# A change to a kernel

A Trainium2 kernel in raw Bass. Each change is traced through the code before it is run; then its result is given, and at the end why.

## The inputs

From the reference program:

~~~python
D_MODEL = 1024
BATCH = 1
SEQ = 256
DEPTH = 1
SSD_INNER = D_MODEL
SSD_HEAD_DIM = 64
SSD_HEADS = SSD_INNER // SSD_HEAD_DIM
SSD_GROUPS = 4
SSD_STATE = 128
SSD_CHUNK = 128
SSD_CONV = 4
SSD_BC = SSD_GROUPS * SSD_STATE
SSD_CONV_CH = SSD_INNER + 2 * SSD_BC
DT_MIN = 0.001
DT_MAX = 0.1
ATT_HEAD_DIM = 64
ATT_HEADS = D_MODEL // 128
ATT_INNER = ATT_HEADS * ATT_HEAD_DIM
Q_BLOCK = 128
N_GROUPS = 4
EXPERTS_PER_GROUP = 4
N_EXPERTS = N_GROUPS * EXPERTS_PER_GROUP
TOP_K = 2
EXPERT_FF = D_MODEL // 2
IN_SIZES = (SSD_INNER, SSD_CONV_CH, SSD_HEADS, ATT_INNER, ATT_INNER, ATT_INNER, ATT_HEADS, D_MODEL, D_MODEL)
N_IN = sum(IN_SIZES)
N_MOD = 6
DEEPNORM_ALPHA = (2 * DEPTH) ** 0.25
DEEPNORM_BETA = (8 * DEPTH) ** -0.25
LN_EPS = 1e-5
DEPTH_2 = 2
HEAD_DIM = 64
ROPE_THETA = 10000.0
NORM_EPS = 1e-6
QUERY_BLOCK = 128
N_MEM = 256
SWA_HEADS = 8
SWA_KV_HEADS = 2
SWA_WINDOW = 128
NSA_HEADS = 8
NSA_KV_GROUPS = 2
NSA_CMP_BLOCK = 32
NSA_CMP_STRIDE = 16
NSA_SEL_BLOCK = 64
def setup_inputs(seed=0):
    out = dict(first_inputs(seed))
    for name, value in second_inputs(seed + 1).items():
        if name != "x":
            out[name + "_2"] = value
    return out
def setup_inputs(seed=0):
    import zlib
    import numpy as np
    out = dict(_drawn_inputs(seed))
    spreads = {}
    factors = {'b_mod': 3.553,
     'conv_b': 5.441,
     'd_skip': 3.688,
     'ssd_norm_w': 4.55,
     'b_router_group': 6.046,
     'b_router_expert': 8.0,
     'swa_sinks_2': 3.651,
     'nsa_pe_k_2': 8.0,
     'mla_q_norm_2': 3.851,
     'norm_xattn_2': 3.464}
    for name, (base, spread) in spreads.items():
        noise = np.random.default_rng([zlib.crc32(name.encode()), seed]).standard_normal(out[name].shape)
        drawn = base * np.exp(spread * noise) if base else spread * noise
        out[name] = jnp.asarray(drawn.astype(out[name].dtype))
    for name, factor in factors.items():
        out[name] = (out[name] * factor).astype(out[name].dtype)
    return out
~~~

## The kernel

This version passes the check below. Parts that the changes do not touch are left out, as marked.

~~~python
from contextlib import ExitStack
import numpy as np
import concourse.bass as bass
from concourse import mybir
F32 = mybir.dt.float32
F32R = mybir.dt.float32r
I32 = mybir.dt.int32
ALU = mybir.AluOpType
ACT = mybir.ActivationFunctionType
AX_X = mybir.AxisListType.X
P = 128
SEQ = 256
TB = SEQ // P
D = 1024
KD = D // P
HALF = 512
LN_EPS = 1e-5
# ... lines 18 to 34 left out
ALPHA = float(2.0 ** 0.25)
LAYERS = 2
HEADS, HD = 8, 64
# ... lines 38 to 40 left out
MLA_Q, MLA_KV, MLA_QK, MLA_ROPE = 384, 256, 96, 32
XH, XD = 4, 128
# ... lines 43 to 48 left out
IN_ORDERS = ([1, 0, 2, 3, 4, 5], [0, 1, 2, 4, 3, 5])
# ... lines 50 to 52 left out
G_MIX, G_XATTN, G_MEM, G_FFN, G_QN, G_KVN, G_PEK, G_PEV, G_END = (
    int(v) for v in np.cumsum([0, KD, KD, KD, KD, MLA_Q // P, MLA_KV // P, 16, 16]))
class Bank:
    def __init__(self, ap, full, free, given=0):
        self.ap, self.full, self.free, self.given = ap, full, free, given
        self.start, self.per, self.uses, self.total = {}, {}, {}, given
    def begin(self, part, per_round):
        self.part, self.start[part], self.per[part], self.uses[part] = part, self.total, per_round, {}
    def turn(self, name, rnd=0):
# ... lines 62 to 69 left out
    def nth(self, part, name, rnd=0):
        return self.start[part] + rnd * self.per[part] + self.uses[part][rnd if part == "layer" else 0].index(name) + 1
class Steps:
    def __init__(self, eng, sem):
        self.eng, self.sem, self.base, self.n, self.rnd, self.per = eng, sem, 0, 0, 0, 0
    def begin(self, rnd, per):
        self.n, self.rnd, self.per = 0, rnd, per
    def done(self, ins):
        ins.then_inc(self.sem, 1)
        self.n += 1
    def settle(self):
        self.eng.wait_ge(self.sem, self.base + self.rnd * self.per + self.n)
# ... lines 82 to 84 left out
        self.n, self.rnd, self.per = 0, 0, 0
class Named:
    def __init__(self, sem, **parts):
        self.sem, self.parts, self.start, total = sem, {}, {}, 0
        for part, (rounds, names) in parts.items():
# ... lines 90 to 92 left out
    def at(self, part, name, rnd=0):
        names = self.parts[part]
        if isinstance(names, tuple):
            return self.start[part] + rnd * len(names[0]) + names[rnd].index(name) + 1
        return self.start[part] + rnd * len(names) + names.index(name) + 1
# ... lines 98 to 104 left out
LAYER_CHUNKS = ([f"in{i}" for i in IN_ORDERS[0]] + ["g0", "qb", "kvb", "g1", "g2", "cmp", "g3", "g4", "g5"]
# ... lines 106 to 121 left out
    done = sum(GATE_PARTS_AT[:n])
# ... lines 123 to 150 left out
    place, at, landed = {}, 0, [0] * SLOTS
    for part, (rounds, names) in PARTS.items():
# ... lines 153 to 165 left out
def two_blocks(nc, t, out):
    with ExitStack() as ctx, nc.allow_non_contiguous_dma(reason="small vectors turned onto partitions"):
        def sb(name, shape, dt=F32):
            return ctx.enter_context(nc.sbuf_tensor(name, shape, dt))
        def sem(name):
            return ctx.enter_context(nc.semaphore(name))
        ring_at = -(-nc.sbuf_base // 32) * 32
        ring = sb("ring", [P, SLOTS, SLOT])
        x_rows = sb("x_rows", [P, TB, D])
# ... lines 175 to 177 left out
        h_t = sb("h_t", [P, KD, SEQ])
        ident = sb("ident", [P, P])
# ... lines 180 to 209 left out
        bn = sb("bn", [P, TB, 2, 6])
        mean_var = sb("mean_var", [P, TB, 2])
        square_sum = sb("square_sum", [P, TB])
        var_in = sb("var_in", [P, TB])
        rstd = sb("rstd", [P, TB])
        g_col = sb("g_col", [P, G_END])
# ... lines 216 to 233 left out
        def view(at, *shape):
            n = int(np.prod(shape))
            assert at + n <= ARENA, (at, shape)
            v = arena[:, at:at + n]
            if len(shape) == 2:
                v = v.rearrange("p (a b) -> p a b", b=shape[1])
            elif len(shape) == 3:
                v = v.rearrange("p (a b c) -> p a b c", b=shape[1], c=shape[2])
            return v
        GATES_AT = 12 * D + CONV_TILES * (SEQ + CONV_K - 1) + TB * D
        at = 0
        mod = view(at, 6, D)
# ... lines 246 to 255 left out
        pair_y = view(at + 2 * D, 1, D)
        expert_t = view(at + 3 * D, 2, HALF)
        hid_t = view(at + 4 * D, KF, P)
        place = view(at + 4 * D + 512, TB, PICKS)
        gate_of = view(at + 4 * D + 768, TB, PICKS)
# ... lines 261 to 266 stand in the diff
        xbc_pad = view(at, CONV_TILES, PAD)
        conv_tanh = view(at, CONV_TILES, SEQ)
        decay = view(at, TB * SSD_GROUPS, SSD_R, P)
        ln_rows = view(at, 4, D)
# ... lines 271 to 273 left out
        resid = view(at, TB, D)
# ... lines 275 to 293 left out
        at = 0
# ... lines 295 to 331 left out
        at = S_AT + 3072
# ... lines 333 to 338 left out
        QT_AT, LAT_AT = TB * PW + TB * 3 * D + 2816, TB * PW + TB * 3 * D + 2816 + 8192
# ... lines 340 to 345 left out
        for rnd in range(LAYERS):
# ... lines 347 to 353 left out
        mix_high, mix_low = view_r("mix_high", LAT_AT + KD * SEQ, KD, SEQ), first_low
# ... lines 355 to 365 left out
        S, PT = bank("s", 2, 2), bank("p", 4, 2)
        O, X = bank("o", 6, 1), bank("x", 7, 1)
# ... lines 368 to 378 left out
        M0, M1, MO, MX = (Bank(b.ap, sem(f"expert_{n}_full"), sem(f"expert_{n}_free"), given)
# ... lines 380 to 394 left out
        high_ready = Named(sem("high_ready"), first=(1, FIRST_SPLIT), layer=(LAYERS, SPLITS))
        low_ready = Named(sem("low_ready"), first=(1, FIRST_SPLIT), layer=(LAYERS, SPLITS))
        x_high = Named(sem("x_high"), layer=(LAYERS, SPLIT_X))
# ... lines 398 to 402 left out
        pick_ready, pick_g_ready = sem("pick_ready"), sem("pick_g_ready")
        expert_tanhed = sem("expert_tanhed")
# ... lines 405 to 411 stand in the diff
        gy_ready = sem("gy_ready")
        rows = Named(sem("rows_ready"), first=(1, ["h_left", "h_right", "gy", "mg", "h2"]),
                     layer=(LAYERS, ["swa", "nsa", "twice", "lat", "mk", "blk", "hcv", "ob", "mem", "merged", "xattn", "ffn"]))
        masked = Named(sem("scores_masked"), first=(1, [step_tag(s) for s in FOX_STEPS]), layer=(LAYERS, [step_tag(s) for s in LAYER_STEPS]))
        probs = Named(sem("probs_ready"), first=(1, [step_tag(s) for s in FOX_STEPS]), layer=(LAYERS, [step_tag(s) for s in LAYER_STEPS]))
        in_layer, in_mem = sem("in_layer"), sem("in_mem")
        mod_parts = sem("mod_parts")
        g_col_ready, last_used = sem("g_col_ready"), sem("last_used")
# ... lines 420 to 423 left out
        def chunk(eng, part, name, rnd=0):
# ... lines 425 to 433 left out
        def _(pe):
# ... lines 435 to 445 left out
            def turned(part, tag, n, rnd=0, first=None):
                for r in range(max(0, n - 2) if first is None else first, n):
                    b = (X, O)[r % 2]
                    pe.wait_ge(b.free, b.nth(part, f"{tag}{r}", rnd))
# ... lines 450 to 650 left out
            for c in range(TB):
# ... lines 652 to 658 left out
                ins.then_inc(PT.full, 1)
# ... lines 660 to 695 left out
            def gather(q, name="taken"):
                pe.wait_ge(pick_ready, q + 1)
                for j, b in enumerate((MO, MX)):
                    claim(b, name, q - 1)
                    for i in range(4):
                        k = 4 * j + i
                        for tb in range(TB):
# ... lines 703 to 720 stand in the diff
            n_pairs = pe.value_load(rounds_i[0:1, 1:2], min_val=PAIRS, max_val=PAIRS * ROUNDS)
            gather(0, "taken")
            for b in EXPERT_BANKS:
                b.end(1)
            for b, n in ((M0, 2), (M1, 2), (MO, 2), (MX, 2)):
                b.begin("moe", n)
            for b in (MO, MX):
                pe.wait_ge(b.free, b.nth("start", "taken"))
            with pe.Fori(0, n_pairs) as q:
# ... lines 730 to 732 left out
                for b in (MO, MX):
# ... lines 734 to 747 left out
                pe.wait_ge(M1.free, M1.nth("moe", "up", q))
# ... lines 749 to 758 left out
                pe.wait_ge(M0.free, M0.nth("moe", "hid", q))
# ... lines 760 to 767 left out
            for y in (MO, MX):
                pe.wait_ge(y.free, n_pairs * 2 + 2)
            pe.wait_ge(M1.free, n_pairs * 2 + M1.given)
            scatter(stop=True)
            end()
            def gain_columns(l):
                claim(X, "g_col", l)
                pe.wait_ge(in_layer, 16 * 11 * (l + 1))
                pe.transpose(X.ap[:, 0:G_END], stage[0:G_END, :], ident[0:G_END, 0:G_END]).then_inc(X.full, 1)
            def mix_rows(l, r):
                if l == 0:
# ... lines 779 to 784 stand in the diff
                    for tb in range(TB):
                        ins = pe.transpose(b.ap[:, i * SEQ + tb * P:i * SEQ + (tb + 1) * P], x_rows[:, tb, (2 * r + i) * P:(2 * r + i + 1) * P], ident[:, :])
                ins.then_inc(b.full, 1)
            begin("layer")
            for l in range(LAYERS):
# ... lines 790 to 793 left out
                for at_i, i in enumerate(IN_ORDERS[l]):
                    name, n = f"in{i}", IN_AT[i + 1] - IN_AT[i]
                    w = split_chunk(name, KD, n, l)
                    if at_i:
                        product_rows("layer", name, name, (mix_high, mix_low), w, KD, 0, n, l)
                        continue
                    for kh in range(2):
                        for j, b in enumerate((X, O)):
                            pe.wait_ge(b.free, b.nth("layer", f"mix{2 * kh + j}", l))
                        for tb, b in enumerate(banks_of("layer", name)):
                            if kh == 0:
                                claim(b, name, l)
                            for k in range(kh * KD // 2, (kh + 1) * KD // 2):
                                for i_p, (x, a) in enumerate(passes((mix_high, mix_low), w)):
                                    ins = pe.matmul(b.ap[:, 0:n], x[:, k, tb * P:(tb + 1) * P], a[:, k, 0:n],
                                                    start=k == 0 and i_p == 0, stop=k == KD - 1 and i_p == 2)
                            if kh == 1:
                                ins.then_inc(b.full, 1)
                            elif tb == 0:
                                for r in range(2, 4):
                                    mix_rows(l, r)
# ... lines 815 to 820 stand in the diff
                turned("layer", "lat", 3, l)
                n = HEADS * MLA_QK
# ... lines 823 to 830 left out
                pe.wait_ge(rows.sem, rows.at("layer", "twice", l))
                turn_rows("nsc", [pair(kc_twice, 0, i) for i in range(4)], l)
                pe.wait_ge(rows.sem, rows.at("layer", "swa", l))
# ... lines 834 to 861 left out
                def mixer_turn(n):
# ... lines 863 to 866 left out
                    pe.wait_ge(probs.sem, probs.at("layer", step_tag(step), l))
                    claim(PT, step_tag(step), l)
                    pe.transpose(PT.ap[:, 0:P], scores[:, n % 2, 0, 0:P], ident[:, :]).then_inc(PT.full, 1)
                def mixer_output(n):
                    step = MIXER_STEPS[n]
                    if step[0] == "cmp":
                        claim(O, step_tag(step), l)
                        pe.wait_ge(PT.free, PT.nth("layer", step_tag(step), l))
# ... lines 875 to 882 left out
                pe.wait_ge(rows.sem, rows.at("layer", "nsa", l))
# ... lines 884 to 895 left out
                        pe.wait_ge(rows.sem, rows.at("layer", "mk", l))
# ... lines 897 to 904 left out
                        pe.wait_ge(rows.sem, rows.at("layer", "blk", l))
# ... lines 906 to 912 left out
                        pe.wait_ge(rows.sem, rows.at("layer", "hcv", l))
# ... lines 914 to 923 left out
                        pe.wait_ge(rows.sem, rows.at("layer", "ob", l))
# ... lines 925 to 936 left out
                pe.wait_ge(rows.sem, rows.at("layer", "mem", l))
# ... lines 938 to 945 left out
                    pe.wait_ge(rows.sem, rows.at("layer", "merged", l))
# ... lines 947 to 955 left out
                pe.wait_ge(rows.sem, rows.at("layer", "xattn", l))
# ... lines 957 to 967 left out
                pe.wait_ge(rows.sem, rows.at("layer", "ffn", l))
# ... lines 969 to 1004 left out
        def _(sync):
            last = [None] * SLOTS
            def sources(part, name, rnd):
                def cols(w, lo, n):
# ... lines 1009 to 1076 left out
            sync.wait_ge(MX.full, MX.given)
# ... lines 1078 to 1085 left out
                        load_pair(p, again * PAIRS + p)
            for s in range(SLOTS):
                where, count = done_with[PAIR_CHUNKS[s]]
# ... lines 1089 to 1097 stand in the diff
            sync.wait_ge(out_ready, 1)
            sync.dma_start(out[0].rearrange("(b p) n -> p b n", p=P), h_rows[:, :, :]).then_inc(stored, 16)
            sync.wait_ge(stored, 16)
        @block.gpsimd
        def _(pool):
            st = Steps(pool, pool_steps)
            st.done(pool.memset(ident[:, :], 0.0))
# ... lines 1105 to 1131 left out
            pool.sem_inc(consts, 1)
            def root(part, name, rnd=0, dst=rstd):
                pool.wait_ge(var_ready.sem, var_ready.at(part, name, rnd))
                pool.tensor_tensor(dst[:, :], var_in[:, :], half_power[:, :], ALU.pow).then_inc(rstd_ready.sem, 1)
# ... lines 1136 to 1149 left out
        def _(act):
            st = Steps(act, act_steps)
            act.wait_ge(in_c, 16)
            act.activation(c_act[:, :], c_col[:, :], ACT.Tanh, scale=0.5).then_inc(c_tanh, 1)
# ... lines 1154 to 1158 left out
            act.dma_start(x_rows[:, :, :], t["x"][0].rearrange("(b p) n -> p b n", p=P)).then_inc(in_x, 16)
# ... lines 1160 to 1165 left out
            def copy_turned(part, tag, n, dst, rnd=0, size=P):
                for r in range(n):
# ... lines 1168 to 1170 left out
                    act.activation(d, b.ap[0:size, 0:d.shape[1] * SEQ].rearrange("p (k n) -> p k n", n=SEQ), ACT.Copy).then_inc(b.free, 1)
            def take(part, name, dst, func=ACT.Copy, scale=1.0, rnd=0, only=range(2)):
                for i in only:
# ... lines 1174 to 1181 left out
                    act.activation(d, src, func, scale=scale if isinstance(scale, float) else scale[:, i:i + 1]).then_inc(b.free, 1)
# ... lines 1183 to 1185 left out
            def make_high(name, rnd, *free, part="layer"):
                slot, count, per = PLACE[part, name]
                act.wait_ge(landed[slot], count + rnd * per)
                for where, value in free:
# ... lines 1190 to 1195 stand in the diff
                    if i == 0:
                        act.wait_ge(b.full, b.nth("layer", f"{tag}{k // 2}", rnd))
                    if gains is not None:
                        ins = act.activation(dst[:, k, :], b.ap[:, i * SEQ:(i + 1) * SEQ], ACT.Copy, scale=gains[:, k:k + 1])
                    elif i == 1:
                        ins = act.activation(dst[:, k - 1:k + 1, :], b.ap[:, :].rearrange("p (k n) -> p k n", n=SEQ), ACT.Copy)
# ... lines 1202 to 1213 left out
            def attention(part, steps, rnd=0, filler=None, between={}):
                exp_step(part, steps[0], rnd)
                for n, step in enumerate(steps):
# ... lines 1217 to 1221 left out
                    act.wait_ge(PT.full, PT.nth(part, step_tag(step), rnd))
                    act.activation(probs_t[:, 0:nh, 0:kb, :], PT.ap[:, :].rearrange("p (i b n) -> p i b n", i=4, b=2)[:, 0:nh, 0:kb, :], ACT.Copy)\
                        .then_inc(PT.free, 1)
# ... lines 1225 to 1233 left out
            make_high("xbc1", 0, (rows.sem, rows.at("first", "h_right")), part="first")
# ... lines 1235 to 1239 left out
            act.activation(sp[:, 1], sp[:, 1], ACT.Exp, scale=-1.0).then_inc(sp_exp, 1)
# ... lines 1241 to 1263 left out
            def take_gate_half(name, tb):
                b, i = G[tb], int(name[2:])
                act.wait_ge(b.full, b.nth("first", name))
                act.activation(gate_ssd[:, tb, i * HALF:(i + 1) * HALF], b.ap[:, :], ACT.Tanh, scale=0.5).then_inc(b.free, 1)
# ... lines 1268 to 1273 left out
            act.activation(b_rows[:, :, :], O.ap[:, :].rearrange("p (g n) -> p g n", n=SSD_N), ACT.Copy).then_inc(O.free, 1)
# ... lines 1275 to 1279 left out
            act.activation(states[:, :, :], S.ap[:, :].rearrange("p (g n) -> p g n", n=SSD_R * SSD_P), ACT.Copy).then_inc(S.free, 1)
# ... lines 1281 to 1284 left out
            for i, name in enumerate(["ln1_g", "ln1_b", "ln2_g", "ln2_b"]):
                act.dma_start(ln_rows[:, i, :], t[name].broadcast_to([P, D])).then_inc(in_ln, 16)
            for i in (6, 7):
                b = mod_bank(i)
                act.wait_ge(b.full, b.nth("first", MOD_CHUNKS[i]))
                act.activation(mod_cols(i), b.ap[:, :], ACT.Copy).then_inc(b.free, 1)
# ... lines 1291 to 1305 left out
            def take_tokens(at_q):
                for j, b in enumerate((MO, MX)):
                    act.wait_ge(b.full, at_q)
                    act.activation(taken_t[:, 4 * j:4 * j + 4, :], b.ap[:, :].rearrange("p (k n) -> p k n", n=P), ACT.Copy).then_inc(b.free, 1)
            act.wait_ge(rounds_ready, 1)
            n_pairs = act.value_load(rounds_i[0:1, 1:2], min_val=PAIRS, max_val=PAIRS * ROUNDS)
            take_tokens(MO.nth("start", "taken"))
            with act.Fori(0, n_pairs) as q:
                act.wait_ge(M0.full, M0.nth("moe", "gate", q))
                act.activation(expert_t[:, 0, :], M0.ap[:, :], ACT.Tanh, scale=0.5).then_inc(expert_tanhed, 1)
# ... lines 1316 to 1339 stand in the diff
                act.wait_ge(rstd_ready.sem, rstd_ready.at("layer", "mix", l))
                def take_in(i):
                    if i in PAIRED:
                        take("layer", f"in{i}", lambda tb: proj[:, tb, IN_AT[i]:IN_AT[i + 1]].rearrange("p (r f d) -> p f r d", f=2, d=HD),
                             scale=mix_scale[:, 0, :], rnd=l)
                    else:
                        take("layer", f"in{i}", lambda tb: proj[:, tb, IN_AT[i]:IN_AT[i + 1]], scale=mix_scale[:, 0, :], rnd=l)
                for at_i, i in enumerate(IN_ORDERS[l]):
                    take_in(i)
                    if 1 <= at_i < 4:
                        make_high(f"in{IN_ORDERS[l][at_i + 2]}", l, done(f"in{(0, 2, IN_ORDERS[l][3])[at_i - 1]}"))
# ... lines 1351 to 1353 left out
                act.wait_ge(var_ready.sem, var_ready.at("layer", "qn", l))
                square_rows("layer", "kvn", lambda tb: proj[:, tb, C_KV:C_KR], lambda tb: lat[:, tb, MLA_Q:], l)
                act.activation(branch_g[:, :, :], proj[:, :, C_BG:C_QA], ACT.Tanh, scale=0.5).then_inc(bg_tanhed, 1)
                def take_gate(name):
                    i = int(name[1:])
                    act.wait_ge(mix_half, l + 1)
# ... lines 1360 to 1374 left out
                def mixer_exp(n):
# ... lines 1376 to 1379 left out
                    act.wait_ge(masked.sem, masked.at("layer", step_tag(step), l))
                    act.activation(scores[:, n % 2, 0, 0:P], scores[:, n % 2, 0, 0:P], ACT.Exp, scale=-1.0).then_inc(probs.sem, 1)
                mixer_exp(0)
                for n, step in enumerate(MIXER_STEPS):
                    if n + 1 < len(MIXER_STEPS):
                        mixer_exp(n + 1)
                    act.wait_ge(PT.full, PT.nth("layer", step_tag(step), l))
                    if step[0] == "cmp":
                        act.activation(probs_t[:, 0, 0, :], PT.ap[:, 0:P], ACT.Copy).then_inc(PT.free, 1)
                    else:
                        kb = keys_of(step) // P
                        act.activation(probs_t[:, :, 0:kb, :], PT.ap[:, :].rearrange("p (i b n) -> p i b n", i=4, b=2)[:, :, 0:kb, :], ACT.Copy)\
                            .then_inc(PT.free, 1)
# ... lines 1393 to 1395 left out
                    if n == AT_CMPH:
                        act.wait_ge(X.full, X.nth("layer", "cmph", l))
                        act.activation(cmp_h[:, 0:2].rearrange("p v g n -> p (v g n)"), X.ap[0:HD, 0:4 * CMP], ACT.Tanh, scale=0.5).then_inc(cmp_tanhed, 1)
# ... lines 1399 to 1440 left out
                def hidden_high(c):
                    act.wait_ge(G1.free, G1.nth("layer", f"gu{c}", l))
                    act.activation(ff_high[:, 2 * c:2 * c + 2, :], ff_t[:, 2 * c:2 * c + 2, :], ACT.Copy).then_inc(ff_high_ready, 1)
                for c in range(KFF // 2):
                    act.wait_ge(G0.full, G0.nth("layer", f"gu{c}", l))
                    act.activation(ff_tmp[:, c % 2, :], G0.ap[:, :], ACT.Tanh, scale=0.5).then_inc(gate_tanhed, 1)
                    make_high(SPLIT[SPLIT.index(f"gu{c}") + 2], l, done(f"gu{c}"))
# ... lines 1448 to 1450 left out
                for c in range(4):
                    if c == 3 and l + 1 < LAYERS:
                        make_high("in0", l + 1, (ff_used, l * 5 + 2))
                    make_high(f"fd{c + 2}", l, (ff_used, l * 5 + c + 1))
# ... lines 1455 to 1460 stand in the diff
        @block.vector
        def _(dve):
            st = Steps(dve, dve_steps)
            def over(v, n):
                return v.unsqueeze(2).broadcast_to([v.shape[0], v.shape[1], n])
            def across(v, n):
                return v.unsqueeze(1).broadcast_to([v.shape[0], n, v.shape[1]])
            def gain_turned(part, tag, tiles, dst, gains, rnd=0):
                for r in range((tiles + 1) // 2):
                    b, n = (X, O)[r % 2], min(2, tiles - 2 * r)
# ... lines 1471 to 1483 stand in the diff
                    elif i == 1:
                        ins = dve.tensor_tensor(dst[:, k - 1:k + 1, :], b.ap[:, :].rearrange("p (k n) -> p k n", n=SEQ),
                                                high[:, k - 1:k + 1, :].bitcast(F32), ALU.subtract)
                    if i == 1:
                        ins.then_inc(b.free, 1)
            def make_low(name, part="layer", rnd=0):
                n, slot = chunk_size(name), PLACE[part, name][0]
                dve.wait_ge(high_ready.sem, high_ready.at(part, *in_round(name, rnd)))
                dve.tensor_tensor(ring_r[:, slot, 0:n], ring[:, slot, 0:n], high_of(name, rnd)[:, 0:n].bitcast(F32), ALU.subtract).then_inc(low_ready.sem, 1)
            def rms_rows(part, name, n, eps, src, dst, rnd=0):
                dve.wait_ge(squares.sem, squares.at(part, name, rnd))
                dve.tensor_scalar(var_in[:, :], square_sum[:, :], 1.0 / n, eps, ALU.mult, ALU.add).then_inc(var_ready.sem, 1)
                dve.wait_ge(rstd_ready.sem, rstd_ready.at(part, name, rnd))
                for tb in range(TB):
                    ins = dve.tensor_scalar(dst(tb), src(tb), rstd[:, tb:tb + 1], None, ALU.mult)
                return ins
            def layer_norm(part, name, src, dst):
                for tb in range(TB):
                    for half in range(2):
                        st.done(dve.bn_stats(bn[:, tb, half, :], src[:, tb, half * HALF:(half + 1) * HALF]))
# ... lines 1504 to 1507 left out
                dve.tensor_scalar(var_in[:, :], mean_var[:, :, 1], LN_EPS, None, ALU.add).then_inc(var_ready.sem, 1)
            def layer_norm_end(part, name, src, dst):
                dve.wait_ge(rstd_ready.sem, rstd_ready.at(part, name))
# ... lines 1511 to 1513 left out
            def scale_shift(v, scale, shift):
                st.done(dve.tensor_tensor(v, v, across(scale, TB), ALU.mult))
                st.settle()
                return dve.tensor_tensor(v, v, across(shift, TB), ALU.add)
            def mask_step(part, step, rnd=0):
# ... lines 1519 to 1521 left out
                scale = {"mla": MLA_QK, "x": XD}.get(kind, HD) ** -0.5
# ... lines 1523 to 1617 left out
            for half, name in enumerate(("h_left", "h_right")):
                cols = slice(half * HALF, (half + 1) * HALF)
# ... lines 1620 to 1751 left out
            dve.tensor_tensor(dt_a[:, 4], X.ap[:, 32:64].rearrange("p (t h) -> p t h", t=TB), dt_a[:, 2], ALU.subtract).then_inc(X.free, 1)
            for r in range(4):
# ... lines 1754 to 1759 left out
                dve.tensor_tensor(xdt[:, tb, hs, :], src, over(dt_a[:, 0, tb, hs], SSD_P), ALU.mult).then_inc(b.free, 1)
# ... lines 1761 to 1763 left out
            dve.tensor_tensor(x_end[:, :, :], xdt[:, 0], over(dt_a[:, 4, 0, :], SSD_P), ALU.mult).then_inc(xdt_ready, 1)
            dve.wait_ge(S.full, S.nth("first", "cb"))
            dve.tensor_copy(cb[:, :, :], S.ap[:, :].rearrange("p (c n) -> p c n", n=P)).then_inc(S.free, 1)
            for i in range(TB * SSD_GROUPS):
# ... lines 1768 to 1770 left out
                dve.tensor_tensor(decay[:, i], b.ap[:, :].rearrange("p (r n) -> p r n", n=P),
                                  over(dt_a[:, 2, c, g * SSD_R:(g + 1) * SSD_R], P), ALU.subtract).then_inc(b.free, 1)
# ... lines 1773 to 1780 left out
            for c in range(TB):
                dve.wait_ge(PT.full, PT.nth("first", f"yd{c}"))
                dve.tensor_tensor(ssd_y[:, c, :], PT.ap[:, :], ssd_y[:, c, :], ALU.add).then_inc(PT.free, 1)
            dve.wait_ge(S.full, S.nth("first", "yo"))
            dve.tensor_tensor(xs[:, 0], S.ap[:, :].rearrange("p (h d) -> p h d", d=SSD_P), over(dt_a[:, 3, 1, :], SSD_P), ALU.mult).then_inc(S.free, 1)
            dve.wait_ge(S.free, S.nth("first", "yo"))
            dve.wait_ge(PT.free, PT.nth("first", "yd1"))
# ... lines 1788 to 1790 left out
            rms_rows("first", "gy", D, LN_EPS, lambda tb: ssd_y[:, tb, :], lambda tb: ssd_y[:, tb, :]).then_inc(rows.sem, 1)
# ... lines 1792 to 1794 left out
            for i in range(2):
                for tb, b in enumerate(G):
                    cols = slice(i * HALF, (i + 1) * HALF)
                    dve.wait_ge(b.full, b.nth("first", f"so{i}"))
                    dve.scalar_tensor_tensor(gate_ssd[:, tb, cols], gate_ssd[:, tb, cols], 1.0, b.ap[:, :], ALU.add, ALU.mult).then_inc(b.free, 1)
# ... lines 1800 to 1804 left out
            add_modulation(11)
            def residual_norm(part, name, gain, shift):
# ... lines 1807 to 1820 stand in the diff
                st.done(dve.tensor_scalar(sink_neg[:, :], sink_neg[:, :], -1.0, None, ALU.mult))
# ... lines 1822 to 1827 stand in the diff
                dve.sem_inc(g_col_ready, 1)
            for i in range(2):
                for tb, b in enumerate(G):
                    cols = slice(i * HALF, (i + 1) * HALF)
                    dve.wait_ge(b.full, b.nth("first", f"o{i}"))
                    dve.scalar_tensor_tensor(resid[:, tb, cols], b.ap[:, :], 0.5, mod[:, 2, cols], ALU.mult, ALU.mult).then_inc(b.free, 1)
            for b in G:
                dve.wait_ge(b.free, b.nth("first", "o1"))
            for b in EXPERT_BANKS:
                dve.sem_inc(b.full, b.given)
                dve.sem_inc(b.free, b.given)
            dve.wait_ge(in_ln, 16 * 4)
            st.done(residual_norm("first", "ln1", ln_rows[:, 0, :], ln_rows[:, 1, :]))
# ... lines 1841 to 1845 left out
            scale_shift(h_rows[:, :, :], mod[:, 4, :], mod[:, 3, :]).then_inc(rows.sem, 1)
# ... lines 1847 to 1866 left out
            dve.tensor_tensor(small(0), rt[:, :, 0:N_GROUPS], over(one(2), N_GROUPS), ALU.subtract).then_inc(route_in, 1)
# ... lines 1868 to 1877 left out
            dve.tensor_tensor(one(12), one(11), one(10), ALU.subtract).then_inc(route_in, 1)
# ... lines 1879 to 1883 left out
            dve.sem_inc(picked_ready, 1)
# ... lines 1885 to 1891 left out
            do(dve.tensor_tensor(small(18), small(13), over(one(16), PER_GROUP), ALU.mult))
            do(dve.tensor_tensor(small(19), small(15), over(one(17), PER_GROUP), ALU.mult))
            do(dve.tensor_tensor(small(18), small(18), small(19), ALU.add))
# ... lines 1895 to 1900 stand in the diff
            st.done(dve.memset(gate_of[:, :, PICKS - 2:], 0.0))
            st.settle()
# ... lines 1903 to 1905 left out
            dve.sem_inc(sums_cleared, 1)
# ... lines 1907 to 1910 left out
            dve.sem_inc(X.free, 1)
# ... lines 1912 to 1920 left out
            dve.sem_inc(rounds_ready, 1)
# ... lines 1922 to 1934 left out
            dve.wait_ge(MX.full, MX.nth("start", "taken"))
            with dve.Fori(0, n_pairs) as q:
                dve.wait_ge(MX.full, q * 2 + 1)
# ... lines 1938 to 1940 left out
                dve.wait_ge(M0.free, M0.nth("moe", "gate", q))
                dve.wait_ge(M1.full, M1.nth("moe", "up", q))
                dve.tensor_tensor(expert_t[:, 0, :], expert_t[:, 1, :], M1.ap[:, :], ALU.mult).then_inc(M1.free, 1)
                dve.wait_ge(M0.full, M0.nth("moe", "hid", q))
# ... lines 1945 to 1971 stand in the diff
                    at_t, made = 0, []
                    for dst, src, tb in pieces:
# ... lines 1974 to 1980 left out
                    for dst, src, tb in pieces:
                        for i in range(2):
                            part = slice(i * half, (i + 1) * half)
# ... lines 1984 to 1996 left out
                for b in G:
                    dve.wait_ge(b.free, b.nth("layer", f"in{IN_ORDERS[l][4]}", l))
                dve.wait_ge(rows.sem, rows.at("layer", "swa", l))
# ... lines 2000 to 2007 left out
                rms_rows("layer", "kvn", MLA_KV, RMS_EPS, lambda tb: proj[:, tb, C_KV:C_KR], lambda tb: lat[:, tb, MLA_Q:], l).then_inc(rows.sem, 1)
# ... lines 2009 to 2015 left out
                dve.wait_ge(rows.sem, rows.at("layer", "nsa", l))
# ... lines 2017 to 2074 left out
                    dve.wait_ge(probs.sem, probs.at("layer", step_tag(step), l))
# ... lines 2076 to 2151 left out
                        rms_rows("layer", "mem", D, RMS_EPS, lambda tb: mem_rows[:, tb, :], lambda tb: mem_rows[:, tb, :], l).then_inc(rows.sem, 1)
# ... lines 2153 to 2167 left out
                rms_rows("layer", "xattn", D, RMS_EPS, lambda tb: x_rows[:, tb, :], lambda tb: h_rows[:, tb, :], l).then_inc(rows.sem, 1)
# ... lines 2169 to 2180 left out
                rms_rows("layer", "ffn", D, RMS_EPS, lambda tb: x_rows[:, tb, :], lambda tb: h_rows[:, tb, :], l).then_inc(rows.sem, 1)
                turned_low("hf", KD, h_low, hf_high, l, g_col[:, G_FFN:])
                make_low("gu1", rnd=l)
                def hidden_low(c):
                    v = ff_t[:, 2 * c:2 * c + 2, :]
                    dve.wait_ge(ff_high_ready, l * (KFF // 2) + c + 1)
                    dve.tensor_tensor(ff_low[:, 2 * c:2 * c + 2, :], v, ff_high[:, 2 * c:2 * c + 2, :].bitcast(F32), ALU.subtract).then_inc(ff_low_ready, 1)
                for c in range(KFF // 2):
# ... lines 2189 to 2193 left out
                        .then_inc(G1.free, 1)
                    make_low(SPLIT[SPLIT.index(f"gu{c}") + 2], rnd=l)
                    if c:
# ... lines 2197 to 2202 stand in the diff
                        make_low("in0", rnd=l + 1)
                    make_low(f"fd{c}", rnd=l)
                for half in range(2):
                    for tb, b in enumerate((S, PT)):
                        x = x_rows[:, tb, half * HALF:(half + 1) * HALF]
                        if half == 0:
                            dve.wait_ge(ffd_part, TB * l + tb + 1)
# ... lines 2210 to 2214 left out
                        elif tb == 0:
                            st.done(ins)
                        else:
# ... lines 2218 to 2228 stand in the diff
            dve.wait_ge(last_rows, 1)
            dve.wait_ge(in_ln, 16 * 5)
            dve.tensor_tensor(h_rows[:, :, :], h_rows[:, :, :], across(x_gain, TB), ALU.mult).then_inc(out_ready, 1)
# ... lines 2232 to 2255 left out
~~~

## The check

Each version is built for the chip and then run in the instruction-level simulator with its race detector on. The run must end, and the outputs must be finite and agree with the reference within bounds. A version can fail by a data race, a semaphore race, a deadlock, NaN or inf, wrong values, a read of memory that it has not written, or a refusal by the build. The simulator fills memory that was never written with NaN and refuses most reads of bytes that still belong to an earlier tile.

## Change 1, to the kernel above

~~~diff
--- before.py
+++ after.py
@@ -261,6 +261,7 @@
         slot_row = view(at + 5 * D, 1, SLOT_TOKENS)
         picked = view(at + 5 * D + 64, TB, N_EXPERTS)
         load_of = view(at + 5 * D + 128, 1, N_EXPERTS)
+        alpha_ident = view(at + 5 * D + 192, 1, P)
         at += 6 * D
         PAD = SEQ + CONV_K - 1
         BIAS_ROW = P - (len(MOD_CHUNKS) - len(MOD_FIRST)) * (HALF // P)
@@ -405,7 +406,7 @@
         z_tanhed = sem("z_tanhed")
         norms = ["mix", "qn", "kvn", "mem", "xattn", "ffn"]
         x_ready = Named(sem("x_ready"), mid=(1, ["x0", "x1"]), layer=(LAYERS, ["ffn0", "ffn1"]))
-        ffd_part, mix_half = sem("ffd_part"), sem("mix_half")
+        ffd_part, mix_half, mix_whole = sem("ffd_part"), sem("mix_half"), sem("mix_whole")
         squares = Named(sem("squares"), first=(1, ["gy"]), layer=(LAYERS, norms), last=(1, ["out"]))
         var_ready = Named(sem("var_ready"), first=(1, ["h", "gy", "ln1", "h2"]), mid=(1, ["ln2"]), layer=(LAYERS, norms), last=(1, ["out"]))
         rstd_ready = Named(sem("rstd_ready"), first=(1, ["h", "gy", "ln1", "h2"]), mid=(1, ["ln2"]), layer=(LAYERS, norms), last=(1, ["out"]))
@@ -703,18 +704,20 @@
                             ins = pe.matmul(b.ap[:, i * P:(i + 1) * P], h_rows[:, tb, k * P:(k + 1) * P], pick[:, tb, :],
                                             start=tb == 0, stop=tb == TB - 1)
                     ins.then_inc(b.full, 1)
-            def scatter(start=False, stop=False):
+            def scatter(stop=False):
                 for tb, b in enumerate((S, PT)):
                     for half in range(2):
                         ins = pe.matmul(b.ap[:, half * HALF:(half + 1) * HALF], pick_t[:, 0, tb * P:(tb + 1) * P],
-                                        pair_y[:, 0, half * HALF:(half + 1) * HALF], start=start, stop=stop)
+                                        pair_y[:, 0, half * HALF:(half + 1) * HALF], start=False, stop=stop)
                     if stop:
                         ins.then_inc(b.full, 1)
             begin("mid")
             pe.wait_ge(sums_cleared, 1)
             claim(S, "sums")
             claim(PT, "sums")
-            scatter(start=True)
+            for tb, b in enumerate((S, PT)):
+                for half in range(2):
+                    pe.matmul(b.ap[:, half * HALF:(half + 1) * HALF], alpha_ident[:, 0, :], x_rows[:, tb, half * HALF:(half + 1) * HALF], start=True, stop=False)
             for b in EXPERT_BANKS:
                 b.begin("start", 0)
             pe.wait_ge(rounds_ready, 1)
@@ -779,6 +782,8 @@
                     pe.wait_ge(x_ready.sem, x_ready.at("mid", f"x{r // 2}"))
                 else:
                     pe.wait_ge(x_ready.sem, x_ready.at("layer", f"ffn{r // 2}", l - 1))
+                if r >= 2:
+                    pe.wait_ge(mix_whole, 4 * l + r - 1)
                 b = (X, O)[r % 2]
                 claim(b, f"mix{r}", l)
                 for i in range(2):
@@ -815,6 +820,7 @@
                     used["layer", name] = (b, name)
                 def gate_product(name):
                     product_rows("layer", name, name, h_t, keys(chunk(pe, "layer", name, l), KD, HALF), KD, 0, HALF, l)
+                pe.wait_ge(mix_whole, 4 * (l + 1))
                 gate_product("g0")
                 pe.wait_ge(rows.sem, rows.at("layer", "lat", l))
                 turn_rows("lat", [lambda tb, k=k: lat[:, tb, k * P:(k + 1) * P] for k in range(5)], l)
@@ -1089,9 +1095,7 @@
                 used["moe", f"slot{s}"] = (where, lambda rnd, count=count: count(n_rounds * PAIRS - 1))
                 last[s] = ("moe", f"slot{s}", 0)
             for rnd in range(LAYERS):
-                for name in LAYER_CHUNKS:
-                    if (name, rnd) == ("in0", 1):
-                        continue
+                for name in [f"in{i}" for i in IN_ORDERS[rnd][rnd:]] + LAYER_CHUNKS[6:]:
                     if name == "fd5" and rnd + 1 < LAYERS:
                         load("layer", "in0", rnd + 1)
                     load("layer", name, rnd)
@@ -1190,6 +1194,11 @@
                     act.wait_ge(where, value)
                 n = chunk_size(name)
                 act.activation(high_of(name, rnd)[:, 0:n], ring[:, slot, 0:n], ACT.Copy).then_inc(high_ready.sem, 1)
+            def whole_rows(l, half):
+                for k in range(half * KD // 2, (half + 1) * KD // 2):
+                    ins = act.activation(h_t[:, k, :], (X, O)[k // 2 % 2].ap[:, k % 2 * SEQ:(k % 2 + 1) * SEQ], ACT.Copy, scale=g_col[:, G_MIX + k:G_MIX + k + 1])
+                    if k % 2:
+                        ins.then_inc(mix_whole, 1)
             def turned_high(tag, tiles, dst, rnd, gains=None, start=0):
                 for k in range(start, tiles):
                     b, i = (X, O)[k // 2 % 2], k % 2
@@ -1316,24 +1325,23 @@
                 act.wait_ge(M1.full, M1.nth("moe", "turned", q))
                 act.activation(pick_t[:, 0, :], M1.ap[:, 0:SEQ], ACT.Copy).then_inc(M1.free, 1)
                 take_tokens(MO.nth("moe", "taken", q))
-                for half, b in enumerate((MO, MX)):
-                    act.wait_ge(b.full, b.nth("moe", "out", q))
-                    act.activation(pair_y[:, 0, half * HALF:(half + 1) * HALF], b.ap[:, :], ACT.Copy).then_inc(b.free, 1)
             for l in range(LAYERS):
                 def done(tag):
                     b = banks_of("layer", tag)[1]
                     return b.full, b.nth("layer", tag, l)
                 if l == 0:
-                    make_high("in1", l, (last_used, 1))
-                    make_high("in0", l)
+                    make_high("in1", l)
+                    make_high("in0", l, (last_used, 1))
                     act.wait_ge(g_col_ready, 1)
                     turned_high("mix", KD // 2, mix_high, l, g_col[:, G_MIX:])
+                    whole_rows(l, 0)
                 turned_high("mix", KD, mix_high, l, g_col[:, G_MIX:], KD // 2)
                 if l == 0:
                     act.wait_ge(x_ready.sem, x_ready.at("mid", "x1"))
                 else:
                     act.wait_ge(x_ready.sem, x_ready.at("layer", "ffn1", l - 1))
                 square_rows("layer", "mix", lambda tb: x_rows[:, tb, :], lambda tb: rope_tmp[:, 0, tb * D:(tb + 1) * D], l)
+                whole_rows(l, 1)
                 if l:
                     make_high("in1", l)
                 make_high("in2", l)
@@ -1455,6 +1463,7 @@
                 if l + 1 < LAYERS:
                     act.wait_ge(g_col_ready, l + 2)
                     turned_high("mix", KD // 2, mix_high, l + 1, g_col[:, G_MIX:])
+                    whole_rows(l + 1, 0)
             act.wait_ge(x_ready.sem, x_ready.total)
             square_rows("last", "out", lambda tb: x_rows[:, tb, :], lambda tb: h_rows[:, tb, :])
             act.dma_start(x_gain[:, :], t["norm_final_2"].rearrange("(a n) -> a n", a=1).broadcast_to([P, D])).then_inc(in_ln, 16)
@@ -1471,13 +1480,11 @@
                     dve.wait_ge(b.full, b.nth(part, f"{tag}{r}", rnd))
                     dve.tensor_tensor(dst[:, 2 * r:2 * r + n, :], b.ap[:, 0:n * SEQ].rearrange("p (k n) -> p k n", n=SEQ),
                                       over(gains[:, 2 * r:2 * r + n], SEQ), ALU.mult).then_inc(b.free, 1)
-            def turned_low(tag, tiles, dst, high, rnd, gains=None, whole=None, start=0):
+            def turned_low(tag, tiles, dst, high, rnd, gains=None, start=0):
                 for k in range(start, tiles):
                     b, i = (X, O)[k // 2 % 2], k % 2
                     if i == 0:
                         dve.wait_ge(x_high.sem, x_high.at("layer", f"{tag}{k // 2}", rnd))
-                        if whole is not None:
-                            dve.tensor_tensor(whole[:, k:k + 2, :], b.ap[:, :].rearrange("p (k n) -> p k n", n=SEQ), over(gains[:, k:k + 2], SEQ), ALU.mult)
                     if gains is not None:
                         ins = dve.scalar_tensor_tensor(dst[:, k, :], b.ap[:, i * SEQ:(i + 1) * SEQ], gains[:, k:k + 1],
                                                        high[:, k, :].bitcast(F32), ALU.mult, ALU.subtract)
@@ -1807,14 +1814,7 @@
                 st.done(dve.scalar_tensor_tensor(resid[:, :, :], x_rows[:, :, :], ALPHA, resid[:, :, :], ALU.mult, ALU.add))
                 st.settle()
                 layer_norm(part, name, resid, x_rows)
-                if part == "mid":
-                    layer_columns(0)
                 layer_norm_end(part, name, resid, x_rows)
-                if part == "mid":
-                    for half in range(2):
-                        cols = slice(half * HALF, (half + 1) * HALF)
-                        scale_shift(x_rows[:, :, cols], gain[:, cols], shift[:, cols]).then_inc(x_ready.sem, 1)
-                    return None
                 return scale_shift(x_rows[:, :, :], gain, shift)
             def layer_columns(l):
                 dve.wait_ge(in_layer, 16 * 11 * (l + 1))
@@ -1822,6 +1822,7 @@
                 for i in range(2):
                     st.done(dve.tensor_scalar(w2_k[:, i, :], w2[:, 0, :], 0.5, None, ALU.mult))
                 st.done(dve.tensor_scalar(w2_v[:, :], w2[:, 1, :], 0.5, None, ALU.mult))
+            def take_columns(l):
                 dve.wait_ge(X.full, X.nth("layer", "g_col", l))
                 dve.tensor_copy(g_col[:, :], X.ap[:, 0:G_END]).then_inc(X.free, 1)
                 dve.wait_ge(X.free, X.nth("layer", "g_col", l))
@@ -1895,6 +1896,7 @@
             for tb in range(TB):
                 st.done(dve.tensor_tensor(gates[:, tb, :].rearrange("p (g e) -> p g e", g=N_GROUPS), over(rt_s[:, 8, tb, :], PER_GROUP),
                                           across(rt_s[:, 18, tb, :], N_GROUPS), ALU.mult))
+            st.done(dve.tensor_scalar(alpha_ident[:, 0, :], ident[:, :], ALPHA, None, ALU.mult))
             st.done(dve.memset(pick_t[:, 0, :], 0.0))
             st.done(dve.memset(pair_y[:, 0, :], 0.0))
             st.done(dve.memset(place[:, :, PICKS - 2:], 0.0))
@@ -1945,27 +1947,64 @@
                 dve.tensor_copy(hid_t[:, :, :], M0.ap[:, :].rearrange("p (k n) -> p k n", n=P)).then_inc(M0.free, 1)
                 dve.wait_ge(M1.full, M1.nth("moe", "turned", q))
                 pick_slots(q + 1, pick_g, True).then_inc(pick_g_ready, 1)
+                for half, b in enumerate((MO, MX)):
+                    cols = slice(half * HALF, (half + 1) * HALF)
+                    dve.wait_ge(b.full, b.nth("moe", "out", q))
+                    dve.tensor_tensor(pair_y[:, 0, cols], b.ap[:, :], mod[:, 5, cols], ALU.mult).then_inc(b.free, 1)
+            dve.sem_inc(last_used, 1)
+            def mix_low_part(l, r):
+                turned_low("mix", 2 * r + 2, mix_low, mix_high, l, g_col[:, G_MIX:], 2 * r)
+            make_low("in1")
             for tb, b in enumerate((S, PT)):
                 dve.wait_ge(b.full, b.nth("mid", "sums"))
-                dve.tensor_tensor(resid[:, tb, :], b.ap[:, :], mod[:, 5, :], ALU.mult).then_inc(b.free, 1)
-            dve.sem_inc(last_used, 1)
+                for half in range(2):
+                    st.done(dve.bn_stats(bn[:, tb, half, :], b.ap[:, half * HALF:(half + 1) * HALF]))
+            st.settle()
+            for tb in range(TB):
+                st.done(dve.bn_aggr(mean_var[:, tb, :], bn[:, tb, :, :].rearrange("p a b -> p (a b)")))
+            st.settle()
+            dve.tensor_scalar(var_in[:, :], mean_var[:, :, 1], LN_EPS, None, ALU.add).then_inc(var_ready.sem, 1)
+            take_columns(0)
+            def gained(half):
+                cols = slice(half * HALF, (half + 1) * HALF)
+                for tb, b in enumerate((S, PT)):
+                    ins = dve.scalar_tensor_tensor(x_rows[:, tb, cols], b.ap[:, cols], mean_var[:, tb, 0:1], ln_rows[:, 2, cols], ALU.subtract, ALU.mult)
+                    if half:
+                        ins.then_inc(b.free, 1)
+                    else:
+                        st.done(ins)
+            def scaled(half):
+                cols = slice(half * HALF, (half + 1) * HALF)
+                for tb in range(TB):
+                    ins = dve.scalar_tensor_tensor(x_rows[:, tb, cols], x_rows[:, tb, cols], rstd[:, tb:tb + 1], ln_rows[:, 3, cols], ALU.mult, ALU.add)
+                    if tb == 0:
+                        st.done(ins)
+                ins.then_inc(x_ready.sem, 1)
+            gained(0)
+            st.settle()
+            dve.wait_ge(rstd_ready.sem, rstd_ready.at("mid", "ln2"))
+            scaled(0)
+            gained(1)
+            mix_low_part(0, 0)
+            mix_low_part(0, 1)
             for b in (S, PT):
                 dve.wait_ge(b.free, b.nth("mid", "sums"))
-            residual_norm("mid", "ln2", ln_rows[:, 2, :], ln_rows[:, 3, :])
-            def mix_low_part(l, r):
-                turned_low("mix", 2 * r + 2, mix_low, mix_high, l, g_col[:, G_MIX:], h_t, 2 * r)
+            scaled(1)
+            st.settle()
+            mix_low_part(0, 2)
+            mix_low_part(0, 3)
+            make_low("in0")
+            layer_columns(0)
             for l in range(LAYERS):
-                if l == 0:
-                    make_low("in1", rnd=l)
-                    mix_low_part(l, 0)
-                    mix_low_part(l, 1)
-                mix_low_part(l, 2)
-                mix_low_part(l, 3)
+                if l:
+                    mix_low_part(l, 2)
+                    mix_low_part(l, 3)
                 dve.wait_ge(squares.sem, squares.at("layer", "mix", l))
                 dve.tensor_scalar(var_in[:, :], square_sum[:, :], 1.0 / D, RMS_EPS, ALU.mult, ALU.add).then_inc(var_ready.sem, 1)
                 dve.wait_ge(rstd_ready.sem, rstd_ready.at("layer", "mix", l))
                 dve.tensor_scalar(mix_scale[:, 1, :], mix_scale[:, 0, :], 0.5, None, ALU.mult).then_inc(mix_half, 1)
-                make_low("in1" if l else "in0", rnd=l)
+                if l:
+                    make_low("in1", rnd=l)
                 make_low("in2", rnd=l)
                 make_low(f"in{IN_ORDERS[l][3]}", rnd=l)
                 def rope(pieces, half, cos, sin):
@@ -2197,6 +2236,7 @@
                         hidden_low(c - 1)
                     if c == 1 and l + 1 < LAYERS:
                         layer_columns(l + 1)
+                        take_columns(l + 1)
                 hidden_low(KFF // 2 - 1)
                 for c in range(2, 6):
                     if c == 5 and l + 1 < LAYERS:
@@ -2218,11 +2258,10 @@
                             ins.then_inc(x_ready.sem, 1)
                     if half == 0 and l + 1 < LAYERS:
                         mix_low_part(l + 1, 0)
+                        mix_low_part(l + 1, 1)
                 for b in (S, PT):
                     dve.wait_ge(b.free, b.nth("layer", "ffd", l))
                 dve.sem_inc(x_ready.sem, 1)
-                if l + 1 < LAYERS:
-                    mix_low_part(l + 1, 1)
                 st.settle()
             st.end()
             rms_rows("last", "out", D, RMS_EPS, lambda tb: x_rows[:, tb, :], lambda tb: h_rows[:, tb, :]).then_inc(last_rows, 1)
~~~

### Trace

1. Diff in order.
- `alpha_ident` joins the arena at `at + 5 * D + 192`, 128 wide.
- Semaphore `mix_whole` is added.
- `scatter` loses `start`. The opening matmuls on S and PT become `alpha_ident` against `x_rows` with `start=True`.
- `mix_rows` waits on `mix_whole` for r >= 2, and PE waits for `4 * (l + 1)` before `g0`.
- The sync load order for round 1 follows `IN_ORDERS[1]`.
- ACT gains `whole_rows`, which reads banks X and O and writes `h_t`. It loses the `pair_y` copies, and the `last_used` wait moves from in1 to in0.
- DVE `turned_low` loses `whole`, and `layer_columns` is split to give `take_columns`.
- DVE writes `pair_y` times `mod[:, 5]`. The mid norm is rewritten straight from S and PT into `x_rows`. In layer 1 the second mix-low part moves up.

2. Does `alpha_ident` fit? `slot_row` starts at 5D, `picked` is 5D+64..96, `load_of` is 5D+128..144, and the new view is 5D+192..320. That lies below `at += 6 * D`. It is written by `st.done(dve.tensor_scalar(alpha_ident...` before the `st.settle()` that precedes `dve.sem_inc(sums_cleared, 1)`, and PE waits for that semaphore. The bytes are ready at first read.

3. Is the accumulation sound? S and PT have two banks each, and each 512-column half is one bank. Each half gets one `start=True`; later scatters use `start=False`, and the last has `stop=True`. `pick_t` and `pair_y` are still zeroed, so a first scatter before any pair adds nothing. The sum is ALPHA·x plus the scattered rows. Scaling `pair_y` columns by `mod[:, 5]` commutes with the scatter, which mixes only rows, so the values agree.

4. Who frees MO and MX after "out"? ACT did, and now DVE does, with one `then_inc(b.free, 1)` per bank per trip. `pe.wait_ge(y.free, n_pairs * 2 + 2)` keeps its count. At trip q DVE waits for "out" after `pick_g_ready`; the printed ACT work (turned, taken) needs nothing later from DVE. No cycle appears. `mod[:, 5]` is complete after `take_modulation(11)`.

5. Mid norm by hand. bn_stats reads four 512-column banks, a settle follows, then bn_aggr, another settle, and `var_in`. `gained(0)` forms (z − mean)·g for the left half. A settle and the `rstd_ready` wait follow, and `scaled(0)` multiplies by rstd, adds b and raises `x_ready` to x0. `gained(1)` increments S.free and PT.free. The waits on `b.nth("mid", "sums")` precede `scaled(1)`, so its read is fenced. Each scalar_tensor_tensor has at most one PSUM input. PE has finished reading the old `x_rows` because S.full and PT.full came first.

6. Is there a deadlock through x1? PE mix0 and mix1 need x0 and the `g_col` release from `take_columns(0)`, which DVE issues earlier. ACT then makes high parts 0 and 1, DVE makes low parts 0 and 1, and `scaled(1)` gives x1. PE mix2 needs x1, X.free and `mix_whole >= 1`; mix3 needs 2. `whole_rows(0, 0)` supplies 1 and 2, and `whole_rows(0, 1)` supplies 3 and 4 before `g0`. In layer 1 the counts are 5, 6 and 8, which match `4 * l + r - 1` and `4 * (l + 1)`. Mix1 of layer 1 needs only `ffn0`, so the earlier low part is not blocked by the second half. The PE lines around that call are left out.

7. What of load order and `last_used`? Round 0 still loads 1, 0, 2, 3, 4, 5. Round 1 loads 1, 2, 4, 3, 5, with in0 early as before. `last_used` is now incremented before the sums wait, so it no longer implies that the last scatter has read `pair_y` and `pick_t`. It is also a bare `sem_inc` after an unawaited `tensor_tensor` that reads `mod[:, 5]`. Whether `high_of("in0", 0)` or `high_of("in1", 0)` covers those bytes stands in lines left out, so this is open and not counted.

8. Are `h_t` and `g_col` safe? ACT has waited on `g_col_ready` before the first `whole_rows` of each layer. The copies use the same per-column scale form as `turned_high`. PE reads `h_t` for `g0` after `mix_whole`. `layer_columns(0)` now follows `g_col_ready`, but it still precedes the DVE rope work and the "swa" rows that PE waits for.

9. Who reads banks X and O, and when? In the old form ACT's `turned_high` read X first, and DVE's `whole` and low reads waited on `x_high`. ACT did not return to the bank for that mix. In the new form ACT's order is k=0,1 on X (mix0 high), k=2,3 on O (mix1 high), then `whole_rows(0, 0)`: X, X, O, O. DVE waits only for `x_high.at("layer", "mix0")`, then reads X for k=0 and 1 through `b.ap[:, i * SEQ:(i + 1) * SEQ]`, and reads O after mix1.

10. Does any line order ACT's second read of X against DVE's low read of X? `mix_whole` is awaited only by PE. DVE's `b.free` increment is awaited by PE's claim, not by ACT in `whole_rows`. `x_high` comes before both. So the two reads are unordered, on all 128 partitions of one bank. The Trainium skill's PSUM page says that two engines on one bank and quadrant in the same cycle raise an error, with ScalarE reads against VectorE reads included.

11. Can they really overlap? After x0, DVE first issues `gained(1)`, two 512-wide operations. Meanwhile PE transposes, and ACT runs four high copies and starts the whole copies. DVE's four low operations then fall in the same stretch as ACT's four whole copies, each side walking X then O. The pattern recurs for k=4..7, where ACT's squares lie between but nothing fences the reads, and for layer 1. Overwriting by PE is closed by `pe.wait_ge(mix_whole, 4 * l + r - 1)`; the co-reading is not closed.

12. Weighing. Arithmetic, counts, `h_t` readiness and deadlock close on printed lines. What remains is the unordered ACT and DVE access to banks X and O. It is met first in layer 0, at `whole_rows(0, 0)` beside `mix_low_part(0, 0)` and `mix_low_part(0, 1)`. Second is the weaker `last_used` guard, whose addresses are unseen. The doubt is whether the detector counts two reads of one bank as a conflict. The forecast is a bank conflict, with a pass as the near alternative.

Verdict before the run: it fails with a data race (chance of passing: 46 in 100).

### Result

The version failed with a data race.

~~~text
PsumBankConflict: PSUM bank conflict (core 0): DVE READ(ps_x) and the earlier Activation READ(ps_x) both use PSUM bank 7, partitions 0-31, and nothing orders them: the earlier instruction is Activation instruction #174 and engine DVE is only synchronized with Activation instructions through #170.
Prior Instruction I-8820 : ACT Activation out=[dt.float32@h_t_set+256:[[2048, 128], [1, 256]]] in=[dt.float32@ps_x_set+256:[[512, 128], [1, 256]], 0, dt.float32@g_col_set+1:[[69, 128], [1, 1]], 0] func=ActivationFunctionType.Copy  update:S[mix_whole]++1
Current Instruction I-10608 : DVE TensorScalarPtr wait:S[x_high]>=1 out=[dt.float32r@first_low_50_set:[[2048, 128], [1, 256]]] in=[dt.float32@ps_x_set:[[512, 128], [1, 256]], dt.float32@g_col_set:[[69, 128], [1, 1]], dt.float32@mix_high_60_set:[[2048, 128], [1, 256]]] op0=AluOpType.mult reverse0=False op1=AluOpType.subtract reverse1=False apply_transpose=False is_tensor_scalar_addr=False is_scalar_tensor_tensor=True is_tensor_tensor_scan=False negate_second_output=False 
~~~

## Trying a fix

Steps 9 to 11 found this. The earlier read, Activation #174, writes `h_t` at +256 and raises `mix_whole`: it is `whole_rows(0, 0)` at k=1. The DVE read of `ps_x`, bank 7, is k=0 of `mix_low_part(0, 0)`, waiting only for `x_high` >= 1. DVE needs the matching `mix_whole` count before each low part.

~~~diff
--- before.py
+++ after.py
@@ -1954,4 +1954,5 @@
             dve.sem_inc(last_used, 1)
             def mix_low_part(l, r):
+                dve.wait_ge(mix_whole, 4 * l + r + 1)
                 turned_low("mix", 2 * r + 2, mix_low, mix_high, l, g_col[:, G_MIX:], 2 * r)
             make_low("in1")
~~~

Part r of layer l needs count `4 * l + r + 1`, so every DVE read of X or O follows ACT's last read of that turn, in both layers. No cycle appears on printed lines: `whole_rows(l, 0)` follows mix1's high copies directly, and x1 or `ffn1` is raised before parts 2 and 3 wait. The remaining risk is a hidden fault around the moved `layer_columns(0)` or the `last_used` bytes. A pass is likelier. Chance of passing: 77 in 100.

The patched version passed the check.

The run confirms that waiting for `mix_whole` before each low part clears the conflict, and that the moved `layer_columns(0)` and early `last_used` pass with it; the patched version was not run on a chip. The patch cures the fault. It orders slightly more than the bank needs: low part 0 now also follows ACT's high copies of mix1, and low parts 2 and 3 also follow ACT's squares. The wait on `mix_whole` for r >= 2 in `mix_rows` is now covered by `b.free`.

## Why change 1 failed

The rule is in the Trainium skill's PSUM page: two engines on one bank and quadrant at once collide, a ScalarE read with a VectorE read included. Before the change DVE made `h_t` itself, after `x_high`, so ACT had no second read. On a chip, if the two reads overlap, the hardware raises `PSUM_COLLISION` and colliding reads mostly get wrong data (not run).

The trace in hindsight. The trace reached the real cause; steps 9 and 10 decided it. Recounted and holding: the `mix_whole` thresholds 1, 2 and 4 in layer 0 and 5, 6 and 8 in layer 1; `alpha_ident` at 5D+192..320; round 1's load order 1, 2, 4, 3, 5. The result settles the doubt in step 12: the detector does count two reads of one bank. Step 7 rested on left-out lines: the patched version keeps the early `dve.sem_inc(last_used, 1)` unchanged and passes, so the check does not bear that suspicion out; on a chip it is not run. Step 6 left the PE lines around the mix call unseen, so step 12 said too much when it closed the deadlock on printed lines; the pass shows no deadlock there.

To carry over. When a change adds a PSUM access or moves one to another engine, check that every other engine's access to the same bank and quadrant is ordered before or after it, reads against reads included. The order may run through any chain of waits, but a semaphore that only PE awaits does not by itself order ACT and DVE.
